# A change to a kernel

A Trainium2 kernel in Tile. Each change is traced through the code before it is run; then its result is given, and at the end why.

## The inputs

From the reference program:

~~~python
D_MODEL = 1024
BATCH = 1
SEQ = 256
DEPTH = 2
CTX_LEN = 256
GRID_W = 64
A_HEADS = 4
A_HEAD_DIM = 64
A_WIDTH = A_HEADS * 2 * A_HEAD_DIM
G_HEADS = 4
G_KEY_DIM = 128
G_VAL_DIM = 128
G_QK_WIDTH = G_HEADS * G_KEY_DIM
G_V_WIDTH = G_HEADS * G_VAL_DIM
CONV_K = 5
CHUNK = 64
N_EXPERTS = 16
N_GROUPS = 4
EXPERTS_PER_GROUP = N_EXPERTS // N_GROUPS
TOP_K = 2
GROUP_SCORE_TOPK = 2
D_EXPERT = 512
MOE_BLOCK = 256
Q_BLOCK = 128
ROPE_BASE = 10000.0
EPS = 1e-6
IN_SIZES = (A_WIDTH, A_WIDTH, A_WIDTH, 2 * G_QK_WIDTH + G_V_WIDTH, G_V_WIDTH, 2 * G_HEADS, 2 * G_HEADS, 2 * D_MODEL)
IN_OFFSETS = tuple(sum(IN_SIZES[:i + 1]) for i in range(len(IN_SIZES) - 1))
N_IN = sum(IN_SIZES)
kernel_name = 'hybrid_diffattn_gdn_moe_dit'
~~~

The reference program's inputs, by name, type and shape:

~~~text
x: float32 [1, 256, 1024]
c: float32 [1, 1024]
ctx: float32 [1, 256, 1024]
c_ctx: float32 [1024]
mod_w: float32 [2, 1024, 6144]
mod_b: float32 [2, 6144]
w_in: float32 [2, 1024, 5648]
conv_w: float32 [2, 5, 1536]
lam_q1: float32 [2, 64]
lam_k1: float32 [2, 64]
lam_q2: float32 [2, 64]
lam_k2: float32 [2, 64]
subln_g: float32 [2, 128]
a_log: float32 [2, 2, 4]
dt_bias: float32 [2, 2, 4]
onorm_g: float32 [2, 128]
w_pa: float32 [2, 512, 1024]
w_pb: float32 [2, 512, 1024]
w_o: float32 [2, 1024, 1024]
ln1_g: float32 [2, 1024]
ln1_b: float32 [2, 1024]
router_w: float32 [1024, 16]
router_b: float32 [16]
w_exp1: float32 [2, 16, 1024, 512]
w_exp3: float32 [2, 16, 1024, 512]
w_exp2: float32 [2, 16, 512, 1024]
ln2_g: float32 [2, 1024]
ln2_b: float32 [2, 1024]
~~~

## The kernel

This version passes the check below. Parts that the changes do not touch are left out, as marked.

~~~python
import math
from collections import deque
from contextlib import ExitStack
import numpy as np
import concourse.bass as bass
import concourse.tile as tile
from concourse import mybir
from concourse._compat import with_exitstack
F32 = mybir.dt.float32
F32R = mybir.dt.float32r
BF = mybir.dt.bfloat16
I32 = mybir.dt.int32
AF = mybir.ActivationFunctionType
OP = mybir.AluOpType
# ... lines 15 to 17 left out
D = 1024
NTOK = 512
SEQ_LAT = 256
EPS = 1e-6
ALPHA = 4.0 ** 0.25
NEXP = 16
CAP = 128
BIG = 1.0e30
# ... lines 26 to 31 stand in the diff
    blk = {}
    blk["ident"] = (r == c)
    blk["perm"] = (r == (c ^ 16))
# ... lines 35 to 38 left out
    a, half, fr = (p // 32) % 2, (p // 16) % 2, p % 16
# ... lines 40 to 48 left out
    blk["capP"] = np.concatenate([np.where(c >= r, 0, -BIG), np.where(c <= r, 0, -BIG)], 1)
    blk["lev"] = np.concatenate([(r // (2 * b) == c // (2 * b)) & ((r // b) % 2 == 0) & ((c // b) % 2 == 1)
                                 for b in (16, 32, 64)], 1)
    q = p % 32
    blk["sel2"] = (q[:, None] == np.arange(2)[None, :])
# ... lines 54 to 59 stand in the diff
        n += v.shape[1]
# ... lines 61 to 67 stand in the diff
    names = [chr(97 + i) for i in range(len(dims))]
    return ap.rearrange(f"p ({' '.join(names)}) -> p {' '.join(names)}",
                        **{k: d for k, d in zip(names[:-1], dims[:-1])})
def bc(ap, n):
    return ap[:, :, None].to_broadcast([128, ap.shape[1], n])
def width(ap):
    return math.prod(ap.shape[1:])
# ... lines 75 to 77 left out
    def v(self, *dims, o=0):
        return shaped(self.tile[:, o:o + math.prod(dims)], dims)
    def r(self, *dims, o=0):
        return self.v(*dims, o=o).bitcast(F32R)
class Event:
    def __init__(self, name=""):
        self.on, self.name = False, name
# ... lines 85 to 96 left out
class Scheduler:
# ... lines 98 to 100 left out
        self.slots = {}
        self.limit, self.count = {}, {}
# ... lines 103 to 110 left out
        self.slots[kind] = [list(range(n)), width_]
# ... lines 112 to 123 left out
    def give(self, b):
        self.slots[b.kind][0].append(b.k)
        self.count[b.cls] -= 1
    def spans(self, ap):
        name = ap.tensor.name
        key = self.phys.get(name, name)
        size = 2 if ap.dtype == BF else 4
        dims = ap.ap
# ... lines 132 to 156 left out
        key, a, b = self.spans(ap)
# ... lines 158 to 164 left out
    def rec(self, opts, outs, ins, nbytes=0):
        if self.cur is None:
            opts[0][2]()
            return
        self.cur.q.append(Op(opts, outs, ins, nbytes))
# ... lines 170 to 174 left out
    def free(self, *bufs):
        for b in bufs:
            self.then(lambda b=b: self.give(b))
    def set(self, ev):
        def f():
            ev.on = True
        self.then(f)
    def spawn(self, gen, prio, name=""):
        s = Strand(gen, prio, name)
        self.strands.append(s)
        return s
# ... lines 186 to 279 left out
def tile_kernel(ctx, tc, x_in, c_in, ctx_in, cctx_in, mod_w, mod_b, w_in, conv_w, lam_q1, lam_k1, lam_q2,
# ... lines 281 to 283 left out
    V, S, G, PE = nc.vector, nc.scalar, nc.gpsimd, nc.tensor
    ctx.enter_context(tc.manual_schedule())
    sb = ctx.enter_context(tc.tile_pool(name="sb", bufs=1))
    pp = ctx.enter_context(tc.tile_pool(name="pp", bufs=1, space=PSUM))
    dp = ctx.enter_context(tc.tile_pool(name="dp", bufs=1, space=DRAM))
    h_dram = dp.tile([NTOK, D], F32, name="h_dram")
    y_dram = dp.tile([2 * NTOK, D], F32, name="y_dram")
    x_dram = dp.tile([SEQ_LAT, D], F32, name="x_dram")
# ... lines 292 to 298 left out
        return sb.tile([128, sizes[kind]], F32, name=f"{kind}{k}", tag=f"{kind}{k}", bufs=1)
    SC = Scheduler(make)
# ... lines 301 to 305 left out
    def in_psum(ap):
        return SC.phys.get(ap.tensor.name, "")[:1] == ("bank",)
    def aps(*xs):
        return [x for x in xs if x is not None and not isinstance(x, (int, float))]
    def mm(o, a, b, start, stop):
        n = width(b)
        t = n / 2400 if b.dtype == BF or (b.dtype == F32R and n >= 256) else n / 600
        SC.rec([("PE", max(t, 0.03) + 0.003,
                 lambda: PE.matmul(o, a, b, start=start, stop=stop, skip_group_check=True))], [o], [a, b])
    def mm3(o, a, b, start, stop):
        mm(o, a[0], b[0], start, False)
        mm(o, a[0], b[1], False, False)
        mm(o, a[1], b[0], False, stop)
# ... lines 319 to 321 left out
    def dve(n, ps, r=1.0):
        return 0.065 + n * 0.00104 * (1.0 if ps else r) + (0.06 if ps else 0.0)
    def act(o, a, f=AF.Copy, bias=0.0, scale=1.0, accum_out=None):
        if f == AF.Copy and (not isinstance(bias, float) or not isinstance(scale, float)):
            f = AF.Identity
        k = {} if accum_out is None else {"accum_out": accum_out}
        SC.rec([("ACT", 0.19 + width(o) * 0.00084, lambda: S.activation(o, a, f, bias=bias, scale=scale, **k))],
               aps(o, accum_out), aps(a, bias, scale))
    def cpy(o, a):
        SC.rec([("ACT", 0.19 + width(o) * 0.00084, lambda: S.activation(o, a, AF.Copy, bias=0.0, scale=1.0)),
                ("DVE", dve(width(o), in_psum(a), 0.5), lambda: V.tensor_copy(o, a))], [o], [a])
    def tt(o, a, b, op, e="DVE"):
        opts = [("DVE", dve(width(o), in_psum(a) or in_psum(b)), lambda: V.tensor_tensor(out=o, in0=a, in1=b, op=op)),
                ("POOL", 0.1 + width(o) * 0.00218, lambda: G.tensor_tensor(out=o, in0=a, in1=b, op=op))]
        SC.rec({"DVE": opts[:1], "POOL": opts[1:], "ANY": opts}[e], [o], [a, b])
    def ts(o, a, s1, op0, s2=None, op1=None):
        if op1 is None:
            f = lambda: V.tensor_scalar(o, a, s1, None, op0=op0)
# ... lines 340 to 345 stand in the diff
                 lambda: V.scalar_tensor_tensor(o, a, s, b, op0=op0, op1=op1, **k))],
               aps(o, accum_out), aps(a, s, b))
    def vcopy(o, a):
        SC.rec([("DVE", dve(width(o), in_psum(a), 0.5), lambda: V.tensor_copy(o, a))], [o], [a])
    def vset(o, x, e="DVE"):
# ... lines 351 to 353 left out
        SC.rec([("DVE", dve(width(a), in_psum(a)), lambda: V.tensor_reduce(out=o, in_=a, axis=AX.X, op=op, **k))],
               [o], [a])
    def recip(o, a):
        SC.rec([("DVE", dve(width(o), False), lambda: V.reciprocal(o, a))], [o], [a])
    def dma(o, a, q="SP"):
        eng = {"SP": nc.sync, "POOL": G, "ACT": S}[q]
        SC.rec([(q, 1.0 if q == "POOL" else 0.1, lambda: eng.dma_start(o, a))], [o], [a],
               nbytes=4 * math.prod(o.shape))
    def dram(t, off, ap):
        return bass.AP(tensor=t.tensor, offset=t.offset + off, ap=ap)
    def split(h, lo, a):
        cpy(h, a)
        tt(lo, a, h.bitcast(F32), OP.subtract)
    def rsqrt(y, a, scale, z):
        ts(a, a, scale, OP.mult, EPS, OP.add)
        ts(y.bitcast(I32), a.bitcast(I32), 1, OP.arith_shift_right)
        ts(y.bitcast(I32), y.bitcast(I32), -1.0, OP.mult, float(0x5F3759DF), OP.add)
        for _ in range(3):
# ... lines 372 to 378 stand in the diff
            a = xs[:, i * 512:(i + 1) * 512]
            o = s6[:, i, :]
# ... lines 381 to 403 stand in the diff
    lev = shaped(K["lev"], (3, 128))
    capP = shaped(K["capP"], (2, 128))
    ones = sb.tile([128, 128], F32, name="ones")
    V.memset(ones, 1.0)
    ones_bf = sb.tile([128, 128], BF, name="ones_bf")
    V.memset(ones_bf, 1.0)
    modc = sb.tile([128, 2, 2, 8, 2], F32, name="modc")
    csil = sb.tile([128, 8, 32], F32, name="csil")
    rw = sb.tile([128, 8, 32], F32, name="rw")
    V.memset(rw, 0.0)
    rb = sb.tile([128, 16], F32, name="rb")
    lncols = sb.tile([128, 16], F32, name="lncols")
    stream = []
# ... lines 417 to 510 stand in the diff
    for key in mod_order:
        mod_ev[key] = Event(f"mod{key}")
    def start():
        cr = yield "t5"
# ... lines 515 to 521 left out
        act(th, b0, AF.Tanh, scale=0.5)
        ts(th, th, 0.5, OP.mult, 0.5, OP.add)
# ... lines 524 to 529 stand in the diff
        vset(zt.v(512), 0.0)
# ... lines 531 to 549 stand in the diff
            kind, half = i // 2, i % 2
            if kind < 2:
                bk = b.v(4, 2)
                for j in range(4):
                    mm(bk[:, j, :], part[:, j * 128:(j + 1) * 128], K["sel2"], True, False)
                    mm(bk[:, j, :], br[:, j * 128:(j + 1) * 128], ones[0:1, 0:2], False, True)
                ts(modc[:, l, kind, half * 4:half * 4 + 4, :], bk, float(kind), OP.add)
            else:
                bk = b.v(512)
# ... lines 559 to 572 left out
        Y = Layer()
        Y.l, Y.last = l, l == 1
        Y.n0 = 256 if l else 0
        Y.ntk = 512 - Y.n0
        Y.tiles = (2, 3) if l else (0, 1, 2, 3)
        Y.streams = (0,) if l else (0, 1)
        Y.x_ev = [Event(f"x{t}") for t in range(4)]
        Y.h_ev = [Event("h_ctx"), Event("h_lat")]
# ... lines 581 to 589 left out
        Y.x = yield ("page", "page")
# ... lines 591 to 593 left out
    def vectors(Y):
# ... lines 595 to 597 left out
        cb2 = yield "tiny"
        Y.vec, Y.cols = vb, (cb_, cb2)
# ... lines 600 to 603 left out
        for i, t in enumerate((lam_q1, lam_k1, lam_q2, lam_k2)):
            dma(vv[:, 128 + 64 * i:192 + 64 * i], dram(t, l * 64, [[0, 128], [1, 64]]), "POOL")
        dma(vv[:, 384:392], dram(a_log, l * 8, [[0, 128], [1, 8]]), "POOL")
        dma(vv[:, 392:400], dram(dt_bias, l * 8, [[0, 128], [1, 8]]), "POOL")
        tr(b.v(62), vv[:62, 0:128], ident[:62, :62])
# ... lines 609 to 615 stand in the diff
            return cb_.v(32)[:, i:i + 1] if i < 32 else cb2.v(32)[:, i - 32:i - 31]
        Y.cw = cw
        Y.sub_c, Y.on_c = cb2.v(32)[:, 28:29], cb2.v(32)[:, 29:30]
# ... lines 619 to 623 left out
        Y.nlam = vv[:, 402:403]
        tt(Y.nlam, lam[:, 1:2], lam[:, 0:1], OP.subtract)
        ts(Y.nlam, Y.nlam, -lam_init, OP.add)
        Y.nega = vv[:, 404:412]
        act(Y.nega, vv[:, 384:392], AF.Exp)
        ts(Y.nega, Y.nega, -1.0, OP.mult)
        Y.dtb = vv[:, 392:400]
        SC.set(Y.vec_ev)
# ... lines 632 to 640 stand in the diff
            for s in range(2):
                tt(sc[:, :, s], modc[:, 1, 1, :, s], lncols[:, 8:16], OP.mult)
                tt(modc[:, 1, 0, :, s], modc[:, 1, 0, :, s], sc[:, :, s], OP.add)
                tt(modc[:, 1, 1, :, s], modc[:, 1, 1, :, s], lncols[:, 0:8], OP.mult)
            SC.free(w)
        SC.set(Y.hpages_ev)
    def make_h(Y, seg):
        yield Y.hpages_ev
        l, s = Y.l, 1 - seg
# ... lines 650 to 664 stand in the diff
            SC.free(tmp)
        SC.set(Y.h_ev[seg])
        if l == 1:
            for i in (2 * seg, 2 * seg + 1):
                yield Y.prev.comb_ev[i]
# ... lines 670 to 684 stand in the diff
        Y.ktok, Y.vtok = Y.ktb.v(4, 4, 128), Y.vtb.v(4, 4, 128)
        Y.gv = Y.gb.v(16, 32)
        Y.rn = Y.gv[:, 12:14, 0:16].rearrange("p k (t h) -> p k t h", t=4)
        Y.sqb = yield "bank"
        Y.sqs = Y.sqb.v(2, 4, 4)
        SC.set(Y.gdn_ev)
    def conv_worker(Y, jobs):
        l = Y.l
        yield Y.gdn_ev
        yield Y.vec_ev
# ... lines 695 to 734 stand in the diff
        for hd in range(4):
            yield Y.conv_ev[part, hd]
        w, w2 = yield ("tiny", "tiny")
        o = 8 if Y.last and part == 0 else 0
        sq, z = w.v(16)[:, o:], w2.v(16)[:, o:]
        vcopy(sq, Y.sqs[:, 1 - part].rearrange("p a b -> p (a b)")[:, o:])
        rsqrt(Y.gv[:, 13 - part, o:16], sq, 1.0, z)
        SC.free(w, w2)
        if part == 0:
            SC.free(Y.sqb)
            ts(Y.gv[:, 13, o:16], Y.gv[:, 13, o:16], 128.0 ** -0.5, OP.mult)
            SC.set(Y.q_ev)
            return
        for hd in range(4):
            b = yield "bank"
# ... lines 750 to 755 left out
            for t in range(4):
                tr(b.v(4, 128)[:, t, :], kh[:, t, :])
            cpy(Y.ktok[:, :, hd, :], b.v(4, 128))
            SC.free(b)
        SC.set(Y.k_norm_ev)
    def decay_gates(Y):
        l = Y.l
        yield Y.gdn_ev
        yield Y.vec_ev
# ... lines 765 to 771 stand in the diff
        SC.free(b)
        b = yield "bank"
# ... lines 774 to 776 left out
        gv = Y.gv
        def g8(i):
            return shaped(gv[:, i, :], (4, 8))
        X, U, Z2, Z3, SP, BETA, GC, EGC, GT, EGL, KD_, NBE = (g8(i) for i in range(12))
        Y.KB, Y.BETA, Y.GC, Y.EGC, Y.EGL, Y.KD, Y.NBE = X, BETA, GC, EGC, EGL, KD_, NBE
# ... lines 782 to 788 left out
        act(U, U, AF.Exp, scale=-1.0)
# ... lines 790 to 803 left out
        bk = b.v(64)
# ... lines 805 to 826 left out
        for hd in range(4):
# ... lines 828 to 831 left out
        Y.pt = {}
# ... lines 833 to 836 left out
    def build(Y, t):
# ... lines 838 to 840 left out
        gk = yield "bank"
        for hd in range(4):
            kk = Y.kq(hd)[:, t, 0, :]
            mm(gk.v(4, 128)[:, hd], kk, kk, True, True)
        for d in range(2):
            A = Y.pt[t].v(4, 128, o=512 * d)
# ... lines 847 to 880 left out
    def double(Y, groups):
        for t, d in groups:
            si = t // 2
            yield Y.inv_ev[si]
            A, Um = Y.pt[t].v(4, 128, o=512 * d), Y.pt[t].v(4, 128, o=1024 + 512 * d)
# ... lines 886 to 936 left out
        for hd in range(4):
# ... lines 938 to 1025 left out
        Y.ybp = yield ("page", "page")
        SC.set(Y.yb_ev)
    def finish(Y, t):
# ... lines 1029 to 1034 left out
        sv, s2, rs, z = (w.v(32)[:, 4 * i:4 * i + 4] for i in range(4))
        for hd in range(4):
# ... lines 1037 to 1042 left out
        for hd in range(4):
# ... lines 1044 to 1049 left out
    def silu_z(Y):
        yield Y.h_ev[1]
        yield Y.room_ev
        Y.zb = yield "page"
        Y.zT = Y.zb.v(4, Y.ntk)
# ... lines 1055 to 1071 stand in the diff
        Y.qab, Y.kab, Y.vab = yield ("page", "page", "page")
        Y.qT, Y.kT, Y.va = Y.qab.v(4, Y.ntk), Y.kab.v(4, 512), Y.vab.v(4, 512)
        Y.att_n = 0
        SC.set(Y.att_ev)
    def att_worker(Y, jobs):
        yield Y.att_ev
        l = Y.l
        while jobs:
            key, i = jobs.pop(0)
            yield Y.h_ev[1]
# ... lines 1082 to 1104 stand in the diff
                b = yield "bank"
                mm(b.v(256), K["perm"], lat, True, True)
                tt(tmp.v(256), b.v(256), K["sin"], OP.mult)
# ... lines 1108 to 1112 left out
    def attend(Y, jobs):
        yield Y.att_ev
        for key in ("qa", "ka", "va"):
            for i in range(4):
                yield Y.att_j[key, i]
        n0 = Y.n0
        while jobs:
# ... lines 1120 to 1123 left out
            ss, rs, z = wa[:, 16:20], wa[:, 20:24], wa[:, 24:28]
# ... lines 1125 to 1168 left out
        Y.yap = yield ("page", "page")
# ... lines 1170 to 1175 left out
    def merge(Y):
        l, n0, ntk = Y.l, Y.n0, Y.ntk
# ... lines 1178 to 1180 left out
        for br in ("a", "b"):
            if br == "b":
# ... lines 1183 to 1185 left out
                SC.free(Y.zb, Y.ob, Y.gb)
                Y.mH = yield ("page", "page")
                Y.mL = yield ("page", "page")
# ... lines 1189 to 1204 stand in the diff
                if br == "a":
                    stt(mT(i), sg, 1.0, pb, OP.add, OP.mult)
                else:
                    stt(sg, sg, 1.0, pb, OP.add, OP.mult)
# ... lines 1209 to 1217 left out
        Y.xt = yield ("page", "page")
# ... lines 1219 to 1221 left out
        Y.gr = yield "page"
# ... lines 1223 to 1225 left out
    def out_proj(Y):
        l, n0 = Y.l, Y.n0
        yield Y.merged_ev
        yield Y.xin_ev
        limits(2, 8)
# ... lines 1231 to 1237 stand in the diff
            for i in range(4):
# ... lines 1239 to 1245 stand in the diff
                stt(xt[:, c], xt[:, c], ALPHA, tmp.v(256), OP.mult, OP.add)
                SC.free(tmp)
# ... lines 1248 to 1255 stand in the diff
        Y.lnb = yield "page"
        lg, lb = Y.lnb.v(2, D)[:, 0], Y.lnb.v(2, D)[:, 1]
        rows(lg, ln1_g, l)
        rows(lb, ln1_b, l)
        Y.mr = {}
        for s in Y.streams:
            Y.mr[s] = yield "page"
        for s in Y.streams:
# ... lines 1264 to 1266 left out
            tmp = yield "t5"
# ... lines 1268 to 1273 left out
        Y.sco = yield "bank"
        SC.set(Y.rows_ev)
    def moe_in(Y, i):
        t = Y.tiles[i]
        yield Y.wo_ev[t]
        xt = Y.xt[t // 2].v(2, D)[:, t % 2]
# ... lines 1280 to 1285 left out
        for hf in range(2):
            hb, hc, b = yield ("t5", "t5", "bank")
            perm = hb.v(4, 128).rearrange("p j q -> p q j")
            def half(v):
# ... lines 1290 to 1306 left out
        tt(xt, xt, Y.lnb.v(2, D)[:, 0], OP.mult, "POOL")
        tt(xt, xt, Y.lnb.v(2, D)[:, 1], OP.add, "POOL")
        SC.set(Y.res_ev[i])
    def moe_free(Y):
# ... lines 1311 to 1317 stand in the diff
        xs = yield ("page", "page")
        Y.xs = [xs[i // 2].v(1024, o=(i % 2) * 1024) for i in range(4)]
        Y.xsp = xs
        Y.ysp = yield "page"
# ... lines 1322 to 1325 left out
        Y.rt = yield "page"
# ... lines 1327 to 1379 left out
        Y.codes_i, Y.toks_i, Y.RK, Y.rh = codes_i, toks_i, RK, rh
        for e0 in range(0, NEXP, 4):
            b, ot, ot2 = yield ("bank", "t5", "t5")
            bk = b.v(16, 2)
# ... lines 1384 to 1397 left out
        Y.wts = wts
# ... lines 1399 to 1410 left out
        Y.more_i = more_i
# ... lines 1412 to 1428 left out
    def expert_in(Y):
        for e in range(NEXP):
            yield Y.xs_ev[e]
            xp = yield "xp"
            xh, xl = (xp.r(8, 128, o=o) for o in (0, 1024))
# ... lines 1434 to 1441 left out
    def expert_up(Y):
        l = Y.l
        for e in range(NEXP):
            yield Y.xT_ev[e]
            xp = Y.xp.pop(e)
            xh, xl = (xp.r(8, 128, o=o) for o in (0, 1024))
            bs = []
# ... lines 1449 to 1460 stand in the diff
    def expert_mid(Y):
        for e in range(NEXP):
            yield Y.up_ev[e]
            bs = Y.up.pop(e)
# ... lines 1465 to 1475 left out
    def expert_down(Y):
        l = Y.l
        for e in range(NEXP):
# ... lines 1479 to 1492 stand in the diff
    def expert_out(Y):
        nt = len(Y.tiles)
        for e in range(NEXP):
            yield Y.down_ev[e]
            ys = Y.ys.pop(e)
# ... lines 1498 to 1510 left out
    def overflow(Y):
        l, nt = Y.l, len(Y.tiles)
        wp = [SC.take("page") for _ in range(2)]
# ... lines 1514 to 1573 left out
    def ln_columns():
        cr, b = yield ("t5", "bank")
        dma(cr.v(512)[:8, :128], dram(ln2_g, 0, [[128, 8], [1, 128]]), "POOL")
        dma(cr.v(512)[8:16, :128], dram(ln2_b, 0, [[128, 8], [1, 128]]), "POOL")
        tr(b.v(16), cr.v(512)[:16, :128], ident[:16, :16])
        vcopy(lncols, b.v(16))
# ... lines 1580 to 1585 stand in the diff
        for s in Y.streams:
            yield from mod_rows(Y.gr2.v(2, D)[:, s], Y.l, 5, s)
        SC.set(Y.crows_ev)
    def combine(Y, Z, i):
        t = Y.tiles[i]
        yp = yield "page"
        y2 = yp.v(2, D)
        dma(yp.v(2048), y_dram[i * 256:(i + 1) * 256, :].rearrange("(p k) d -> p (k d)", k=2), ("SP", "ACT")[i % 2])
        yield Y.crows_ev
        xt = Y.xt[t // 2].v(2, D)[:, t % 2]
        act(y2[:, 0], y2[:, 0], AF.Identity, scale=Y.wts[:, i, 0:1])
        stt(y2[:, 0], y2[:, 1], Y.wts[:, i, 1:2], y2[:, 0], OP.mult, OP.add)
# ... lines 1598 to 1616 stand in the diff
        for i in range(len(Y.tiles)):
            yield Y.comb_ev[i]
        SC.free(Y.lnb2, Y.gr2)
    def open_layer(Y):
        R4, R2 = range(4), range(2)
        Y.q_ev = Event("q")
        Y.pt_ev = [Event(f"pt{i}") for i in R2]
        Y.blk_ev = [Event(f"blk{i}") for i in R4]
        Y.inv_ev = [Event(f"inv{i}") for i in R2]
# ... lines 1626 to 1629 left out
        Y.att_t = [Event(f"att{t}") for t in R4]
        Y.att_j = {(k, i): Event(f"{k}{i}") for k in ("qa", "ka", "va") for i in R4}
        Y.xp, Y.up, Y.mid, Y.ys = {}, {}, {}, {}
        for n in ("code", "xs", "xT", "up", "mid", "down"):
            setattr(Y, n + "_ev", [Event(f"{n}{e}") for e in range(NEXP)])
        Y.crows_ev = Event("crows")
        Y.conv_ev = {(p, h): Event(f"conv{p}{h}") for p in range(3) for h in range(4)}
        Y.scat = []
        sp = SC.spawn
# ... lines 1639 to 1642 left out
        sp(vectors(Y), 2, "vec")
        sp(h_pages(Y), 2, "hp")
        for seg in R2:
            sp(make_h(Y, seg), 2, f"h{seg}")
# ... lines 1647 to 1653 stand in the diff
        sp(norms(Y, 0), 4, "normq")
        sp(chunk_pages(Y), 2.7, "pt")
        for t in R4:
            sp(build(Y, t), 2.7 + .01 * t, f"build{t}")
        for si in R2:
            sp(invert(Y, si), 2.2 + .1 * si, f"inv{si}")
            a = 2 * si
            sp(double(Y, [(a, 0), (a + 1, 0)]), 2.75 + .02 * si, f"dbl{si}f")
# ... lines 1662 to 1679 left out
        sp(out_proj(Y), 6.9, "wo")
        sp(moe_rows(Y), 7, "rows")
        for i in range(len(Y.tiles)):
            sp(moe_in(Y, i), 6 + .01 * i, f"min{i}")
# ... lines 1684 to 1714 stand in the diff
        'router_b', 'w_exp1', 'w_exp3', 'w_exp2', 'ln2_g', 'ln2_b']
_OUTS = [((1, 256, 1024), 'float32')]
def kernel(**inputs):
# ... lines 1718 to 1722 left out
    for name in _INS + ['consts']:
        a = C_ARR if name == 'consts' else np.ascontiguousarray(inputs[name])
        arrays[f"in_{name}_dram"] = a
        args.append(nc.dram_tensor(f"in_{name}_dram", a.shape, mybir.dt.from_np(a.dtype), kind="ExternalInput").ap())
    for i, (shape, dtype) in enumerate(_OUTS):
        dt = mybir.dt.from_np(np.dtype(dtype))
        args.append(nc.dram_tensor(f"out_{i}_dram", shape, dt, kind="ExternalOutput").ap())
# ... lines 1730 to 1733 left out
~~~

## The check

Each version is built for the chip and then run in the instruction-level simulator with its race detector on. The run must end, and the outputs must be finite and agree with the reference within bounds. A version can fail by a data race, a semaphore race, a deadlock, NaN or inf, wrong values, a read of memory that it has not written, or a refusal by the build. The simulator fills memory that was never written with NaN and refuses most reads of bytes that still belong to an earlier tile. Tile gives a tile its slot at its first write; tiles of one tag take their slots in the order in which the code first writes them, while other ready work may be reordered; a deadlock over slots is found when the kernel is built. The race detector takes semaphore waits and drains, with what follows from them, as order. Queue order serves between TensorE's matmuls and transposes, except in the row-tile case below; on another engine it does not order a compute instruction's write after an earlier compute instruction's read, whatever the distance. It also counts as data races, when nothing orders them, two engines on one PSUM bank and 32-partition quadrant, reads included; two matmuls from different row tiles of one tiling mode into one bank and quadrant; and two Pool instructions in which different Q7 cores both read or both write the same 16 partitions, the cores being counted from each operand's start partition. A wait on an engine's compute instruction covers its earlier compute instructions. Most reads of SBUF or PSUM bytes last written under another tensor's name are refused, padding included.

## Change 1, to the kernel above

~~~diff
--- before.py
+++ after.py
@@ -26,6 +26,7 @@
 G_MIN = -120.0
 N_PAGE, N_T5, N_TINY, N_BANK = 20, 16, 14, 8
 SHARED = {"raw": "page", "hl": "page", "xp": "page"}
+C_BF = ("lev", "triS", "iota1", "capA", "capP")
 def const_layout():
     p = np.arange(128)
     r, c = p[:, None], p[None, :]
@@ -54,6 +55,7 @@
     blk["selR"] = (q[:, None] == np.arange(16)[None, :])
     blk["p2"] = (2 * p)[:, None]
     blk["pref"] = np.broadcast_to(16 - np.arange(16)[None, :], (128, 16))
+    blk = dict(sorted(blk.items(), key=lambda kv: kv[0] not in C_BF))
     off, n = {}, 0
     for k, v in blk.items():
         off[k] = (n, v.shape[1])
@@ -61,7 +63,6 @@
     arr = np.concatenate([np.asarray(v, np.float32) for v in blk.values()], 1)
     return off, np.ascontiguousarray(arr)
 C_OFF, C_ARR = const_layout()
-C_BF = ("lev", "triS", "iota1", "capA", "capP")
 def shaped(ap, dims):
     if len(dims) == 1:
         return ap
@@ -340,6 +341,10 @@
         else:
             f = lambda: V.tensor_scalar(o, a, s1, s2, op0=op0, op1=op1)
         SC.rec([("DVE", dve(width(o), in_psum(a), 0.5), f)], [o], aps(a, s1, s2))
+    def affine(o, a, s, b):
+        SC.rec([("ACT", 0.19 + width(o) * 0.00084, lambda: S.activation(o, a, AF.Identity, bias=b, scale=s)),
+                ("DVE", dve(width(o), in_psum(a), 0.5),
+                 lambda: V.tensor_scalar(o, a, s, b, op0=OP.mult, op1=OP.add))], [o], [a, s, b])
     def stt(o, a, s, b, op0, op1, accum_out=None):
         k = {} if accum_out is None else {"accum_out": accum_out}
         SC.rec([("DVE", dve(width(o), in_psum(a) or in_psum(b)),
@@ -372,7 +377,7 @@
             tt(z, a, y, OP.mult)
             stt(z, z, -0.5, y, OP.mult, OP.mult)
             stt(y, z, 1.5, y, OP.add, OP.mult)
-    def normalize(xs, w):
+    def moments(xs, w):
         s6 = shaped(w[:, 0:12], (2, 6))
         mv, rs, z = w[:, 12:14], w[:, 14:15], w[:, 15:16]
         for i in range(2):
@@ -381,23 +386,20 @@
             SC.rec([("DVE", dve(512, False), lambda o=o, a=a: V.bn_stats(o, a))], [o], [a])
         SC.rec([("DVE", 0.08, lambda: V.bn_aggr(mv, s6))], [mv], [s6])
         rsqrt(rs, mv[:, 1:2], 1.0, z)
-        ts(xs, xs, mv[:, 0:1], OP.subtract, rs, OP.mult)
+        return mv[:, 0:1], rs
+    def normalize(xs, w):
+        mu, rs = moments(xs, w)
+        ts(xs, xs, mu, OP.subtract, rs, OP.mult)
     K = {}
     nfl = sum(n for k, (o, n) in C_OFF.items() if k not in C_BF)
     nbf = sum(n for k, (o, n) in C_OFF.items() if k in C_BF)
     cf = sb.tile([128, nfl], F32, name="cf")
     cb = sb.tile([128, nbf], BF, name="cb")
-    fo = bo = 0
     stage = SC.take("page")
+    S.dma_start(stage.v(nbf), consts_in[:, :nbf])
+    S.dma_start(cf, consts_in[:, nbf:])
     for k, (o, n) in C_OFF.items():
-        if k in C_BF:
-            S.dma_start(stage.v(nbf)[:, bo:bo + n], consts_in[:, o:o + n])
-            K[k] = cb[:, bo:bo + n]
-            bo += n
-        else:
-            S.dma_start(cf[:, fo:fo + n], consts_in[:, o:o + n])
-            K[k] = cf[:, fo:fo + n]
-            fo += n
+        K[k] = cb[:, o:o + n] if k in C_BF else cf[:, o - nbf:o - nbf + n]
     V.tensor_copy(cb, stage.v(nbf))
     SC.give(stage)
     ident = K["ident"]
@@ -417,94 +419,119 @@
     shapes, uses = {}, {}
     raw_p, raw_ev, parts, parts_ev = {}, {}, {}, {}
     def add(key, k, n, sp, t, off, rs, ks, n_uses=1):
-        shapes[key], uses[key] = (k, n), n_uses
-        raw_ev[key], parts_ev[key] = Event(f"raw{key}"), Event(f"parts{key}")
+        raw_ev[key] = Event(f"raw{key}")
+        halves = [] if sp is None else [0] if sp == "" else [0, 1]
+        dims = (k, n // 2) if sp == "n" else (k // 2, n) if sp == "k" else (k, n)
+        for p in halves:
+            shapes[key, p], uses[key, p], parts_ev[key, p] = dims, n_uses, Event(f"parts{key}{p}")
         if ks == n:
             src = dram(t, off, [[rs, 128], [1, k * n]])
         else:
             src = dram(t, off, [[rs, 128], [ks, k], [1, n]])
-        stream.append((key, src, sp, (k * n,) if ks == n else (k, n)))
+        stream.append((key, src, sp, (k, n), ks == n, halves))
     def loader():
-        for key, src, _, dims in stream:
+        for key, src, _, dims, flat, _ in stream:
             b = yield "raw"
-            dma(b.v(*dims), src)
+            dma(b.v(math.prod(dims)) if flat else b.v(*dims), src)
             raw_p[key] = b
             SC.set(raw_ev[key])
     def splitter():
-        for key, _, sp, _ in stream:
-            if not sp:
+        for key, _, sp, (k, n), _, halves in stream:
+            if sp is None:
                 continue
             yield raw_ev[key]
-            H, L = yield ("hl", "hl")
-            n = math.prod(shapes[key])
             b = raw_p.pop(key)
-            for o in range(0, n, 1024):
-                m = min(1024, n - o)
-                split(H.r(m, o=o), L.r(m, o=o), b.v(m, o=o))
-            SC.free(b)
-            parts[key] = (H, L)
-            SC.set(parts_ev[key])
-    def wget(key):
-        yield parts_ev[key]
-        return [x.r(*shapes[key]) for x in parts[key]]
-    def wdone(key):
+            for p in halves:
+                w = yield "hl"
+                src = b.v(k, n)
+                if sp == "n":
+                    src = src[:, :, p * (n // 2):(p + 1) * (n // 2)]
+                elif sp == "k":
+                    src = src[:, p * (k // 2):(p + 1) * (k // 2), :]
+                split(w.r(*shapes[key, p]), w.r(*shapes[key, p], o=1024), src)
+                if p == halves[-1]:
+                    SC.free(b)
+                parts[key, p] = w
+                SC.set(parts_ev[key, p])
+    def wget(key, p=0):
+        yield parts_ev[key, p]
+        return [parts[key, p].r(*shapes[key, p], o=o) for o in (0, 1024)]
+    def wdone(key, p=0):
         def f():
-            uses[key] -= 1
-            if not uses[key]:
-                for b in parts.pop(key):
-                    SC.give(b)
+            uses[key, p] -= 1
+            if not uses[key, p]:
+                SC.give(parts.pop((key, p)))
         SC.then(f)
     NI = w_in.shape[2]
-    def add_win(l, key, c0, n=256, n_uses=1):
-        add((l,) + key, 8, n, True, w_in, l * D * NI + c0, NI, 128 * NI, n_uses)
+    def add_win(l, key, c0, n=256, sp="n", n_uses=1):
+        add((l,) + key, 8, n, sp, w_in, l * D * NI + c0, NI, 128 * NI, n_uses)
     mod_order = []
-    def mods(l, a, b):
-        for i in range(a, b):
+    def mods(l, *which):
+        for i in which:
             mod_order.append((l, i))
             for r in range(2):
-                add((l, "mod", i, r), 4, 512, False, mod_w, l * D * 6144 + r * 512 * 6144 + i * 512, 6144,
+                add((l, "mod", i, r), 4, 512, None, mod_w, l * D * 6144 + r * 512 * 6144 + i * 512, 6144,
                     128 * 6144)
-    def add_w4(l, key, t, half):
-        add((l, key, half), 4, 512, True, t, l * 512 * D + half * 512, D, 128 * D)
-    mods(0, 0, 4)
-    for l in range(2):
-        later = [(0, i) for i in range(4, 12)] + [(1, i) for i in range(4)] if l == 0 else \
-            [(1, i) for i in range(4, 12)]
-        def some(n):
-            for _ in range(n):
-                if later:
-                    a, b = later.pop(0)
-                    mods(a, b, b + 1)
-        add_win(l, ("ab",), 3584, 16)
-        for key, c0 in (("gk", 2048), ("gv", 2560), ("gq", 1536)):
-            for i in range(2):
-                add_win(l, (key, i), c0 + 256 * i, n_uses=2)
-        for key, c0 in (("qa", 0), ("ka", 512), ("va", 1024), ("z", 3072)):
-            for i in range(2):
-                add_win(l, (key, i), c0 + 256 * i, n_uses=4 if key == "va" else 2)
-                some(1)
-        for br, gate0, wp in (("a", 3600, w_pa), ("b", 4624, w_pb)):
-            for i in range(4):
-                add_win(l, ("g" + br, i), gate0 + 256 * i, n_uses=2)
-                if i % 2 == 0:
-                    add_w4(l, "p" + br, wp, i // 2)
-                    some(1)
-                    uses[(l, "p" + br, i // 2)] = 4
-        some(12)
-        for i in range(4):
-            add((l, "wo", i), 8, 256, True, w_o, l * D * D + 256 * i, D, 128 * D)
+    COLS = {"gk": 2048, "gv": 2560, "gq": 1536, "qa": 0, "ka": 512, "va": 1024, "z": 3072, "ga": 3600, "gb": 4624}
+    def win(l, *keys):
+        for key in keys:
+            if key == "ab":
+                add_win(l, ("ab",), 3584, 16, "")
+            elif key[0] == "p":
+                half = int(key[-1])
+                add((l, key[:2], half), 4, 512, "n", w_pa if key[1] == "a" else w_pb, l * 512 * D + half * 512, D,
+                    128 * D, 2)
+            else:
+                i, key = int(key[-1]), key[:-1]
+                add_win(l, (key, i), COLS[key] + 256 * i, sp="k" if key == "va" else "n", n_uses=4 if key == "va" else 1)
+    def moe_units(l):
         for e in range(NEXP + 1):
             if e < NEXP:
                 for nm, t in (("w1", w_exp1), ("w3", w_exp3)):
                     for i in range(2):
-                        add((l, nm, e, i), 4, 512, True, t, (l * NEXP + e) * 1024 * 512 + i * 2048, 4096, 512)
+                        add((l, nm, e, i), 4, 512, "k", t, (l * NEXP + e) * 1024 * 512 + i * 2048, 4096, 512)
             if e:
                 for i in range(2):
-                    add((l, "w2", e - 1, i), 2, 1024, True, w_exp2, (l * NEXP + e - 1) * 512 * 1024 + i * 2048, 4096,
+                    add((l, "w2", e - 1, i), 2, 1024, "k", w_exp2, (l * NEXP + e - 1) * 512 * 1024 + i * 2048, 4096,
                         1024)
-    def limits(raw, hl):
+    def wo_units(l):
+        for i in range(4):
+            add((l, "wo", i), 8, 256, "k", w_o, l * D * D + 256 * i, D, 128 * D)
+    mods(0, 0, 2, 1, 3)
+    win(0, "ab", "gk0", "gk1", "gv0", "gv1", "gq0", "gq1", "qa0", "qa1")
+    mods(0, 4)
+    win(0, "ka0", "ka1")
+    mods(0, 5)
+    win(0, "va0", "va1")
+    mods(0, 6)
+    win(0, "z0", "z1")
+    mods(0, 7)
+    for br in "ab":
+        win(0, f"p{br}0", f"g{br}0")
+        mods(0, 8 if br == "a" else 10)
+        win(0, f"g{br}1", f"p{br}1", f"g{br}2")
+        mods(0, 9 if br == "a" else 11)
+        win(0, f"g{br}3")
+    wo_units(0)
+    moe_units(0)
+    mods(1, 0, 2, 1, 3)
+    win(1, "gq0", "gq1", "ab", "gk0")
+    mods(1, 4, 5, 6, 7)
+    win(1, "gk1", "gv0", "gv1", "qa0", "qa1")
+    mods(1, 8)
+    win(1, "ka0", "ka1")
+    mods(1, 9)
+    win(1, "va0", "va1")
+    mods(1, 10)
+    win(1, "z0", "z1")
+    mods(1, 11)
+    for br in "ab":
+        win(1, f"p{br}0", f"g{br}0", f"g{br}1", f"p{br}1", f"g{br}2", f"g{br}3")
+    wo_units(1)
+    moe_units(1)
+    def limits(raw, hl, xp=0):
         def f():
-            SC.limit["raw"], SC.limit["hl"] = raw, hl
+            SC.limit.update(raw=raw, hl=hl, xp=xp, page=N_PAGE - raw - hl - xp)
         SC.then(f)
     csil_ev = Event("csil")
     mod_ev = {}
@@ -524,6 +551,8 @@
         tt(csil[:, :, :2].rearrange("p k s -> p s k"), shaped(b0, (2, 8)), shaped(th, (2, 8)), OP.mult)
         SC.free(cr, b, w)
         SC.set(csil_ev)
+    def later():
+        yield A.h_ev[0]
         dma(rw[:, :, :16], dram(router_w, 0, [[128, 128], [16, 8], [1, 16]]), "POOL")
         dma(rb, dram(router_b, 0, [[0, 128], [1, 16]]), "POOL")
         zt = yield "t5"
@@ -531,19 +560,23 @@
         for i in range(8):
             dma(inv_dram[i // 4][:, (i % 4) * 512:(i % 4) * 512 + 512], zt.v(512), "POOL")
         SC.free(zt)
+        yield A.vec_ev
+        yield from ln_columns()
     def modulation():
         yield csil_ev
         for l, i in mod_order:
+            yield raw_ev[(l, "mod", i, 0)]
+            b = yield "bank"
+            bk = b.v(512)
             for r in range(2):
                 yield raw_ev[(l, "mod", i, r)]
-            br_, pt_, b = yield ("t5", "t5", "bank")
-            br, part, bk = br_.v(512)[0:1, :], pt_.v(512), b.v(512)
-            dma(br_.v(512)[0:2, :], dram(mod_b, l * 6144 + i * 512, [[0, 2], [1, 512]]))
-            for r in range(2):
                 W = raw_p.pop((l, "mod", i, r))
                 for j in range(4):
                     mm(bk[32 * j:32 * j + 32, :], csil[:, 4 * r + j, :], W.v(4, 512)[:, j, :], r == 0, r == 1)
                 SC.free(W)
+            br_, pt_ = yield ("t5", "t5")
+            br, part = br_.v(512)[0:1, :], pt_.v(512)
+            dma(br_.v(512)[0:2, :], dram(mod_b, l * 6144 + i * 512, [[0, 2], [1, 512]]))
             cpy(part, bk)
             SC.free(b)
             b = yield "bank"
@@ -609,7 +642,7 @@
         ts(cb_.v(32), b.v(62)[:, :32], 0.5, OP.mult)
         ts(cb2.v(28), b.v(62)[:, 32:60], 0.5, OP.mult)
         ts(cb2.v(32)[:, 28:29], b.v(62)[:, 60:61], 1.0 - lam_init, OP.mult)
-        vcopy(cb2.v(32)[:, 29:30], b.v(62)[:, 61:62])
+        ts(cb2.v(32)[:, 29:30], b.v(62)[:, 61:62], 0.5, OP.mult)
         SC.free(b)
         def cw(tap, ch):
             i = tap * 12 + ch
@@ -632,9 +665,9 @@
     def h_pages(Y):
         Y.hH = yield ("page", "page")
         Y.hL = yield ("page", "page")
-        for i in range(4):
-            yield mod_ev[(Y.l, i)]
         if Y.l == 1:
+            for i in range(4):
+                yield mod_ev[(1, i)]
             yield ln_ev
             w = yield "tiny"
             sc = w.v(8, 2)
@@ -650,15 +683,16 @@
         for t in (2 * seg, 2 * seg + 1):
             yield Y.x_ev[t]
         for k in range(0, 8, 2):
-            b = yield "bank"
-            tmp = yield "t5"
+            yield mod_ev[l, k // 4]
+            yield mod_ev[l, 2 + k // 4]
+            tmp, b = yield ("t5", "bank")
             p, h = b.v(2, 256), tmp.v(2, 256)
             for kk in range(2):
                 for i in range(2):
                     tr(p[:, kk, i * 128:(i + 1) * 128],
                        Y.x[seg].v(2, D)[:, i, (k + kk) * 128:(k + kk + 1) * 128])
             for kk in range(2):
-                ts(h[:, kk], p[:, kk], modc[:, l, 1, k + kk, s:s + 1], OP.mult, modc[:, l, 0, k + kk, s:s + 1], OP.add)
+                affine(h[:, kk], p[:, kk], modc[:, l, 1, k + kk, s:s + 1], modc[:, l, 0, k + kk, s:s + 1])
             SC.free(b)
             hh, hl = (pg[k // 4].r(4, 512)[:, k % 4:k % 4 + 2, seg * 256:seg * 256 + 256] for pg in (Y.hH, Y.hL))
             split(hh, hl, h)
@@ -670,15 +704,15 @@
         SC.free(Y.x[seg])
     def hpart(Y, k):
         return [pg[k // 4].r(4, 512)[:, k % 4] for pg in (Y.hH, Y.hL)]
-    def proj_T(Y, b, W, c0, n0, m=128):
+    def proj_T(Y, b, W, n0, m=128):
         for k in range(8):
-            mm3(b[:m, n0:512], [w[:, k, c0:c0 + m] for w in W], [x[:, n0:512] for x in hpart(Y, k)], k == 0, k == 7)
+            mm3(b[:m, n0:512], [w[:, k, :] for w in W], [x[:, n0:512] for x in hpart(Y, k)], k == 0, k == 7)
     def gdn_begin(Y):
         yield Y.h_ev[1]
+        limits(2, 4)
         kq = yield ("page", "page")
         Y.kqp = kq
         Y.ktb, Y.vtb = yield ("page", "page")
-        limits(2, 4)
         Y.gb, s0, s1 = yield ("t5", "t5", "t5")
         Y.Sb = (s0, s1)
         Y.kq = lambda hd: kq[hd // 2].v(2, 4, 2, 128)[:, hd % 2]
@@ -695,40 +729,41 @@
         while jobs:
             part, hd = jobs.pop(0)
             key = (l, ("gq", "gk", "gv")[part], hd // 2)
-            W = yield from wget(key)
+            W = yield from wget(key, hd % 2)
             s0 = 1 if Y.last and part == 0 else 0
             if s0 == 0:
                 yield Y.h_ev[0]
             ns = 2 - s0
-            a_, t_, b = yield ("t5", "t5", "bank")
-            proj_T(Y, b.v(512), W, (hd % 2) * 128, s0 * 256)
-            wdone(key)
+            a_, b = yield ("t5", "bank")
+            proj_T(Y, b.v(512), W, s0 * 256)
+            wdone(key, hd % 2)
             ch = part * 4 + hd
-            src = b.v(2, 256)[:, s0:]
-            acc_, th_ = a_.v(512)[:, s0 * 256:], t_.v(512)[:, s0 * 256:]
+            src, th_ = b.v(2, 256)[:, s0:], b.v(512)[:, s0 * 256:]
+            acc_ = a_.v(512)[:, s0 * 256:]
             acc = shaped(acc_, (ns, 256))
             act(acc, src, AF.Identity, scale=Y.cw(2, ch))
             for tap in (0, 1, 3, 4):
                 d = tap - 2
                 lo, hi = max(0, -d), 256 - max(0, d)
                 stt(acc[:, :, lo:hi], src[:, :, lo + d:hi + d], Y.cw(tap, ch), acc[:, :, lo:hi], OP.mult, OP.add)
-            SC.free(b)
             act(th_, acc_, AF.Tanh)
             a4, th4 = shaped(acc_, (2 * ns, 128)), shaped(th_, (2 * ns, 128))
             if part < 2:
                 dst = Y.kq(hd)[:, 2 * s0:, 1 - part, :]
                 stt(dst, th4, 1.0, a4, OP.add, OP.mult)
-                act(th4, dst, AF.Square)
+                SC.free(b)
+                act(a4, dst, AF.Square)
                 for t in range(2 * ns):
-                    mm(Y.sqs[:, 1 - part, 2 * s0 + t, hd:hd + 1], th4[:, t, :], ones[:, 0:1], True, True)
+                    mm(Y.sqs[:, 1 - part, 2 * s0 + t, hd:hd + 1], a4[:, t, :], ones[:, 0:1], True, True)
             else:
                 stt(acc_, th_, 1.0, acc_, OP.add, OP.mult)
+                SC.free(b)
                 tb = yield "bank"
                 for t in range(4):
                     tr(tb.v(4, 128)[:, t, :], a4[:, t, :])
                 cpy(Y.vtok[:, :, hd, :], tb.v(4, 128))
                 SC.free(tb)
-            SC.free(a_, t_)
+            SC.free(a_)
             SC.set(Y.conv_ev[part, hd])
     def norms(Y, part):
         yield Y.gdn_ev
@@ -765,7 +800,7 @@
         yield Y.h_ev[0]
         W = yield from wget((l, "ab"))
         ab_, b = yield ("t5", "bank")
-        proj_T(Y, b.v(512), W, 0, 0, 16)
+        proj_T(Y, b.v(512), W, 0, 16)
         wdone((l, "ab"))
         ab = ab_.v(512)
         cpy(ab[:16, :], b.v(512)[:16, :])
@@ -1055,17 +1090,15 @@
         n0, ntk = Y.n0, Y.ntk
         for hd in range(4):
             key = (Y.l, "z", hd // 2)
-            W = yield from wget(key)
+            W = yield from wget(key, hd % 2)
             if n0 == 0:
                 yield Y.h_ev[0]
-            ta, tb, b = yield ("t5", "t5", "bank")
-            proj_T(Y, b.v(512), W, (hd % 2) * 128, n0)
-            wdone(key)
-            act(ta.v(ntk), b.v(512)[:, n0:], AF.Tanh, scale=0.5)
-            act(tb.v(ntk), b.v(512)[:, n0:], scale=0.5)
+            b = yield "bank"
+            proj_T(Y, b.v(512), W, n0)
+            wdone(key, hd % 2)
+            act(Y.zT[:, hd, :], b.v(512)[:, n0:], AF.Tanh, scale=0.5)
+            stt(Y.zT[:, hd, :], Y.zT[:, hd, :], 1.0, b.v(512)[:, n0:], OP.add, OP.mult)
             SC.free(b)
-            stt(Y.zT[:, hd, :], ta.v(ntk), 1.0, tb.v(ntk), OP.add, OP.mult)
-            SC.free(ta, tb)
         SC.set(Y.z_ev)
     def att_begin(Y):
         yield Y.gdn_ev
@@ -1082,23 +1115,25 @@
             if key == "va":
                 for c in range(2):
                     W = yield from wget((l, key, c))
+                    W2 = yield from wget((l, key, c), 1)
                     if i < 2:
                         yield Y.h_ev[0]
                     b = yield "bank"
                     for k in range(8):
-                        mm3(b.v(256), [x[:, i * 128:(i + 1) * 128] for x in hpart(Y, k)], [w[:, k, :] for w in W],
-                            k == 0, k == 7)
+                        mm3(b.v(256), [x[:, i * 128:(i + 1) * 128] for x in hpart(Y, k)],
+                            [w[:, k % 4, :] for w in (W, W2)[k // 4]], k == 0, k == 7)
                     wdone((l, key, c))
+                    wdone((l, key, c), 1)
                     cpy(Y.va[:, i, c * 256:(c + 1) * 256], b.v(256))
                     SC.free(b)
             else:
                 dst, m0 = (Y.qT, Y.n0) if key == "qa" else (Y.kT, 0)
-                W = yield from wget((l, key, i // 2))
+                W = yield from wget((l, key, i // 2), i % 2)
                 if m0 == 0:
                     yield Y.h_ev[0]
                 tmp, b = yield ("t5", "bank")
-                proj_T(Y, b.v(512), W, (i % 2) * 128, m0)
-                wdone((l, key, i // 2))
+                proj_T(Y, b.v(512), W, m0)
+                wdone((l, key, i // 2), i % 2)
                 cpy(dst[:, i, :], b.v(512)[:, m0:])
                 SC.free(b)
                 lat = dst[:, i, 256 - m0:]
@@ -1189,16 +1224,16 @@
             yp = Y.yap if br == "a" else Y.ybp
             y = [p.r(4, ntk) for p in yp]
             for i in range(8):
-                Wg = yield from wget((l, "g" + br, i // 2))
-                Wp = yield from wget((l, "p" + br, i // 4))
+                Wg = yield from wget((l, "g" + br, i // 2), i % 2)
+                Wp = yield from wget((l, "p" + br, i // 4), (i % 4) // 2)
                 sg_, bg, bp = yield ("t5", "bank", "bank")
-                proj_T(Y, bg.v(512), Wg, (i % 2) * 128, n0)
-                wdone((l, "g" + br, i // 2))
+                proj_T(Y, bg.v(512), Wg, n0)
+                wdone((l, "g" + br, i // 2), i % 2)
                 pb = bp.v(512)[:, :ntk]
                 for k in range(4):
-                    mm3(pb, [w[:, k, (i % 4) * 128:(i % 4 + 1) * 128] for w in Wp], [x[:, k, :] for x in y],
+                    mm3(pb, [w[:, k, (i % 2) * 128:(i % 2 + 1) * 128] for w in Wp], [x[:, k, :] for x in y],
                         k == 0, k == 3)
-                wdone((l, "p" + br, i // 4))
+                wdone((l, "p" + br, i // 4), (i % 4) // 2)
                 sg = sg_.v(ntk)
                 act(sg, bg.v(512)[:, n0:], AF.Tanh, scale=0.5)
                 SC.free(bg)
@@ -1231,7 +1266,8 @@
         Wo = []
         for i in range(4):
             W = yield from wget((l, "wo", i))
-            Wo.append(W)
+            W2 = yield from wget((l, "wo", i), 1)
+            Wo.append((W, W2))
         for t in Y.tiles:
             tk = slice(t * 128 - n0, (t + 1) * 128 - n0)
             xt = Y.xt[t // 2].v(2, D)[:, t % 2]
@@ -1239,7 +1275,7 @@
                 tmp, b = yield ("t5", "bank")
                 for k in range(8):
                     mm3(b.v(256), [p[k // 4].r(4, Y.ntk)[:, k % 4, tk] for p in (Y.mH, Y.mL)],
-                        [w[:, k, :] for w in Wo[i]], k == 0, k == 7)
+                        [w[:, k % 4, :] for w in Wo[i][k // 4]], k == 0, k == 7)
                 c = slice(i * 256, (i + 1) * 256)
                 tt(tmp.v(256), b.v(256), Y.gr.v(2, D)[:, 1 if t < 2 else 0, c], OP.mult)
                 SC.free(b)
@@ -1248,8 +1284,9 @@
             SC.set(Y.wo_ev[t])
         for i in range(4):
             wdone((l, "wo", i))
+            wdone((l, "wo", i), 1)
         SC.free(*Y.mH, *Y.mL, Y.gr)
-        limits(3, 6)
+        limits(3, 6, 2)
     def moe_rows(Y):
         l = Y.l
         yield Y.merged_ev
@@ -1311,7 +1348,7 @@
         for i in range(len(Y.tiles)):
             yield Y.res_ev[i]
         SC.free(Y.lnb, *Y.mr.values())
-        limits(6, 6)
+        limits(6, 6, 2)
     def route(Y):
         l, nt = Y.l, len(Y.tiles)
         yield Y.wo_ev[3]
@@ -1449,12 +1486,12 @@
             for nm in ("w1", "w3"):
                 b = yield "bank"
                 bs.append(b)
-                for i in range(2):
-                    W = yield from wget((l, nm, e, i))
-                    for j in range(4):
-                        mm3(b.v(512), [x[:, 4 * i + j, :] for x in (xh, xl)], [w[:, j, :] for w in W],
-                            i == 0 and j == 0, i == 1 and j == 3)
-                    wdone((l, nm, e, i))
+                for i in range(4):
+                    W = yield from wget((l, nm, e, i // 2), i % 2)
+                    for j in range(2):
+                        k = 2 * i + j
+                        mm3(b.v(512), [x[:, k, :] for x in (xh, xl)], [w[:, j, :] for w in W], k == 0, k == 7)
+                    wdone((l, nm, e, i // 2), i % 2)
             SC.free(xp)
             Y.up[e] = bs
             SC.set(Y.up_ev[e])
@@ -1479,14 +1516,12 @@
             yield Y.mid_ev[e]
             g = Y.mid.pop(e)
             ys = yield ("bank", "bank")
-            for i in range(2):
-                W = yield from wget((l, "w2", e, i))
-                for j in range(2):
-                    k = 2 * i + j
-                    for n in range(2):
-                        mm3(ys[n].v(512), [x.r(4, 128)[:, k] for x in g],
-                            [w[:, j, n * 512:(n + 1) * 512] for w in W], k == 0, k == 3)
-                wdone((l, "w2", e, i))
+            for k in range(4):
+                W = yield from wget((l, "w2", e, k // 2), k % 2)
+                for n in range(2):
+                    mm3(ys[n].v(512), [x.r(4, 128)[:, k] for x in g], [w[:, 0, n * 512:(n + 1) * 512] for w in W],
+                        k == 0, k == 3)
+                wdone((l, "w2", e, k // 2), k % 2)
             SC.free(*g)
             Y.ys[e] = ys
             SC.set(Y.down_ev[e])
@@ -1580,6 +1615,8 @@
         SC.free(cr, b)
         SC.set(ln_ev)
     def combine_rows(Y):
+        yield Y.down_ev[NEXP - 4]
+        limits(4, 6, 2)
         Y.lnb2, Y.gr2 = yield ("page", "page")
         rows(Y.lnb2.v(2, D)[:, 0], ln2_g, Y.l)
         rows(Y.lnb2.v(2, D)[:, 1], ln2_b, Y.l)
@@ -1598,19 +1635,23 @@
         tt(y2[:, 0], y2[:, 0], Y.gr2.v(2, D)[:, 1 if t < 2 else 0], OP.mult)
         stt(xt, xt, ALPHA, y2[:, 0], OP.mult, OP.add)
         w = yield "tiny"
-        normalize(xt, w.v(32))
+        lg, lb = Y.lnb2.v(2, D)[:, 0], Y.lnb2.v(2, D)[:, 1]
+        if Y.last:
+            mu, rs = moments(xt, w.v(32))
+            for o in range(0, D, 512):
+                c = slice(o, o + 512)
+                stt(xt[:, c], xt[:, c], mu, lg[:, c], OP.subtract, OP.mult)
+                stt(xt[:, c], xt[:, c], rs, lb[:, c], OP.mult, OP.add)
+                dma(dram(out, (t - 2) * 128 * D + o, [[D, 128], [1, 512]]), xt[:, c], ("SP", "ACT")[o // 512])
+        else:
+            normalize(xt, w.v(32))
+            SC.set(Z.x_ev[t])
+            if t >= 2:
+                xo = y2[:, 1]
+                tt(xo, xt, lg, OP.mult, "POOL")
+                tt(xo, xo, lb, OP.add, "POOL")
+                dma(x_dram[(t - 2) * 128:(t - 1) * 128, :], xo, "POOL")
         SC.free(w)
-        if Z is not None:
-            SC.set(Z.x_ev[t])
-        if t >= 2:
-            e = "DVE" if Y.last else "POOL"
-            xo = y2[:, 1]
-            tt(xo, xt, Y.lnb2.v(2, D)[:, 0], OP.mult, e)
-            tt(xo, xo, Y.lnb2.v(2, D)[:, 1], OP.add, e)
-            if Y.last:
-                dma(dram(out, (t - 2) * 128 * D, [[D, 128], [1, D]]), xo)
-            else:
-                dma(x_dram[(t - 2) * 128:(t - 1) * 128, :], xo, "POOL")
         SC.free(yp)
         SC.set(Y.comb_ev[i])
     def combine_end(Y):
@@ -1647,7 +1688,7 @@
         sp(gdn_begin(Y), 2, "gdn")
         sp(o_page(), 2, "o")
         sp(decay_gates(Y), 2.5, "ab")
-        jobs = [(1, h) for h in R4] + [(2, h) for h in R4] + [(0, h) for h in R4]
+        jobs = [(p, h) for p in ((0, 1, 2) if Y.last else (1, 2, 0)) for h in R4]
         for i in range(3):
             sp(conv_worker(Y, jobs), 3 + i * .01, f"conv{i}")
         sp(norms(Y, 1), 2.6, "normk")
@@ -1684,31 +1725,31 @@
         sp(moe_free(Y), 6, "mfree")
         sp(route(Y), -1, "route")
         sp(gathers(Y), 4, "gather")
+        sp(combine_rows(Y), 5, "crows")
         return [sp(expert_in(Y), 6.8, "expX"), sp(expert_up(Y), 7, "expU"), sp(expert_mid(Y), 6.5, "expM"),
                 sp(expert_down(Y), 6.9, "expD"), sp(expert_out(Y), 6.5, "expY")]
     A, B = new_layer(0), new_layer(1)
-    SC.limit["raw"], SC.limit["hl"], SC.limit["xp"] = 4, 4, 2
+    limits(6, 4)
     SC.spawn(start(), 0, "start")
     SC.spawn(loader(), 0, "loader")
     SC.spawn(splitter(), 1, "splitter")
     SC.spawn(modulation(), 1.5, "mods")
     SC.spawn(load_x(A), 0, "x")
+    SC.spawn(later(), 2, "later")
     ex = open_layer(A)
     SC.run(ex)
     overflow(A)
-    SC.limit["raw"], SC.limit["hl"] = 2, 4
-    SC.spawn(ln_columns(), 1, "ln")
     B.prev = A
-    SC.spawn(combine_rows(A), 1, "crows")
+    limits(4, 4)
     B.x = A.xt
-    for i in range(4):
-        SC.spawn(combine(A, B, i), 2, f"comb{i}")
+    for n, i in enumerate((2, 3, 0, 1)):
+        SC.spawn(combine(A, B, i), 1.5 + .01 * n, f"comb{i}")
     SC.spawn(combine_end(A), 2, "cend")
     ex = open_layer(B)
     SC.run(ex)
     overflow(B)
-    fin = [SC.spawn(combine_rows(B), 1, "crows")]
-    fin += [SC.spawn(combine(B, None, i), 2, f"comb{i}") for i in range(2)]
+    limits(2, 2)
+    fin = [SC.spawn(combine(B, None, i), 2, f"comb{i}") for i in range(2)]
     SC.run(fin)
 _INS = ['x', 'c', 'ctx', 'c_ctx', 'mod_w', 'mod_b', 'w_in', 'conv_w', 'lam_q1', 'lam_k1', 'lam_q2', 'lam_k2',
         'subln_g', 'a_log', 'dt_bias', 'onorm_g', 'w_pa', 'w_pb', 'w_o', 'ln1_g', 'ln1_b', 'router_w',
~~~

### Trace

1. Hunks in order.
 - `C_BF` moves up, `blk` is sorted bf keys first, and the constants load in two DMAs into `stage` and `cf`.
 - `affine` is new (ACT or DVE). `normalize` splits into `moments` plus one `ts`.
 - Weights: `add`, `splitter`, `wget` and `wdone` work on halves, with H at 0 and L at 1024 of one "hl" page. The stream order is rewritten, and `limits` also sets `xp` and `page`.
 - `later` takes the router loads, the `inv_dram` zeroing and `ln_columns`. `modulation` takes its bank earlier.
 - `on_c` is halved. `make_h` waits per mod half. `proj_T` loses `c0`.
 - `conv_worker` puts the tanh in its PSUM bank. `silu_z` writes `zT` directly.
 - att, merge, `wo` and the experts index halves. `combine_rows` moves into the layer. `combine` writes the last output in halves.
 - `open_layer`: `jobs = [(p, h) for p in ((0, 1, 2) if Y.last else (1, 2, 0)) for h in R4]`.

2. Constants. The sort is stable and `C_OFF` is built after it, so bf keys occupy 0..nbf and the others start at nbf. `cf[:, o - nbf:o - nbf + n]` therefore matches `consts_in[:, nbf:]`. `V.tensor_copy(cb, stage.v(nbf))` follows the DMA. Closed.

3. Half shapes. z: (8,256) with "n" gives (8,128) = 1024 floats. pa: (4,512) gives (4,256). va: (8,256) with "k" gives (4,256). wo is the same. w1: (2,512). w2: (1,1024). ab: "" gives (8,16) and one half. Each fits at 0 and at 1024 of the 2048 floats that `Y.zb.v(4, Y.ntk)` shows a page to hold.
 Up projection: old k = 4i + j; new unit i//2, half i%2, `k = 2 * i + j`. For i = 3, j = 1, k = 7, the last row. Down: k = 3 is unit 1, half 1. Merge at i = 6: unit 1, half 1, columns 0..127 of it, which is column 256 of the unit, as before. These indices agree.

4. Use counts. gk and z halves are each fetched once (`hd // 2`, `hd % 2`); count 1. A p half serves two values of i; count 2. va halves serve four tiles; count 4. wo 1, w1 and w2 1. va0 and va1 together need four hl pages, and the limit is 4. Merge at i = 0 needs pa0 half 0 and ga0 half 0; the stream yields pa0 (2) and ga0 (2), four pages. At i = 4 it needs pa1 and ga2, again four. No starvation from these counts.

5. `modulation` holds a bank while waiting for r = 1. `SC.free(W)` on r = 0 returns a raw slot, and r = 1 is the next stream item, so the loader can serve it. `mod_order` is appended in stream order 0, 2, 1, 3. `make_h` at k = 4 waits for mods 1 and 3, which write columns 4..7 of shift and scale. Closed.

6. The tanh in PSUM: `act(th_, acc_, AF.Tanh)` overwrites `src` after the four taps have read it. ACT writes fp32, which the Trainium skill's PSUM page permits. `stt(dst, th4, 1.0, a4, ...)` has one PSUM tensor input, within that page's limit of one. `SC.free(b)` comes after the `stt`. In `silu_z`, (1 + tanh) is multiplied by z rather than z/2, and the 0.5 on `on_c` compensates; the lines that use `on_c` are left out.

7. The new job order. Does anything rely on q being last? The square sums of both parts share one bank: `Y.sqb = yield "bank"`, `Y.sqs = Y.sqb.v(2, 4, 4)`. Conv writes `Y.sqs[:, 1 - part, ...]`, so q goes to row 1 and k to row 0. `norms` waits only for its own part: `yield Y.gdn_ev`, then `yield Y.conv_ev[part, hd]` for four heads. The hunk ends at line 734 with `yield Y.gdn_ev` and line 735 is the loop, so no hidden line lies between.
 Then `if part == 0: SC.free(Y.sqb)`. In layer 0 the order k, v, q puts the k sums well ahead of that free. In layer 1 the order is q, k, v.

8. Layer 1 by hand. Three workers pop (0,0), (0,1), (0,2), then (0,3). The four q events are set. `norms(Y, 0)` copies row 1 of `sqs`, runs `rsqrt`, and its `SC.free` calls `give(b)`, which does `self.slots[b.kind][0].append(b.k)`. The bank number is now free for any taker. The jobs (1,0)..(1,3) still have to run `mm(Y.sqs[:, 1 - part, 2 * s0 + t, hd:hd + 1], ...)`, and `norms(Y, 1)` still has to run `vcopy(sq, Y.sqs[:, 0] ...)`.

9. Can the k jobs all finish before q's free? The stream for layer 1 is `"gq0", "gq1", "ab", "gk0"`, then `mods(1, 4, 5, 6, 7)`, then `"gk1"`. Between gk0 and gk1 lie eight raw loads of 4×512 floats per partition, 1 MiB each, and `loader` goes in order with raw limit 2 after `gdn_begin`. So heads 2 and 3 of k come long after q's short normalisation. Nothing makes `norms(Y, 0)` wait for k.

10. Is the bank taken again meanwhile? Each of the four modulation units takes a bank for the sums and another for the columns. `decay_gates` takes more, as does each k conv job. The pool is `N_BANK` = 8. The line that picks the slot is left out, but this many takes over eight numbers makes reuse of the returned one very likely under first-in or last-in choice.

11. What follows on reuse. `make` returns a tile with `tag=f"{kind}{k}"`, `bufs=1`; the line shown is for SBUF, and `SC.phys` maps tensor names to ("bank", k), so a bank take likewise appears to give a new tile in one slot. The new tile's first write comes in the code before the k matmuls into the old `sqb` tile. That write needs the slot released; the release depends on every accessor of the old tile, including `sqs` matmuls and the k `vcopy` issued later. PE work after the waiting write sits behind it in program order, so the old tile's matmuls cannot come first. That is a cycle over one slot, found at the build.

12. If the slot were handed over regardless, `vcopy(sq, Y.sqs[:, 0])` could read bytes last written under another name and be refused. That is the second candidate, met only after a successful build.

13. Remaining places. `later` loads `rw` after layer 0's `h_ev[0]`, well before routing. `combine` with `Y.last` applies (x − mu)·g, then ·rs + b, which equals the old formula. `combine_rows` waits for `down_ev[12]`. Page totals under the new limit cannot be formed because the page waits are left out.

14. Weighing. The index changes hold. The job order in layer 1 frees `sqb` before k's sums are written, and it does so on any likely schedule. The forecast is a slot cycle at the build, with a refused stale read as the alternative.

Verdict before the run: it deadlocks (chance of passing: 6 in 100).

### Result

The version deadlocked.

~~~text
DeadlockException: Deadlock detected!
Tile page1_8990 (needed by I-8991, InstDMACopy from kernel.py::365) is waiting for a slot of tag 'page1' (without tag= or offset=, a tile's tag is its name) of pool 'sb' (bufs=1); all of that tag's slots are held by page1_8921.
Tile bank7_8963 (needed by I-8975, InstMatmult from kernel.py::315) is waiting for a slot of tag 'bank7' (without tag= or offset=, a tile's tag is its name) of pool 'pp' (bufs=1); all of that tag's slots are held by bank7_8396.
If the tiles on a line above must be live at the same time, raise bufs= for their tag or give some of them another tag.
  line 1771, in kernel: with _tile.TileContext(nc) as tc:
~~~

## Trying a fix

Steps 8 and 11 found it: `bank7_8396` matches the early-freed `Y.sqb`, and `I-8975`, a matmul, waits for its slot as `bank7_8963`. The `page1` line is likely downstream. The release must follow both square-sum reads, whichever part finishes last.

~~~diff
--- before.py
+++ after.py
@@ -722,4 +722,5 @@
         Y.sqb = yield "bank"
         Y.sqs = Y.sqb.v(2, 4, 4)
+        Y.sq_left = 2
         SC.set(Y.gdn_ev)
     def conv_worker(Y, jobs):
@@ -776,6 +777,10 @@
         rsqrt(Y.gv[:, 13 - part, o:16], sq, 1.0, z)
         SC.free(w, w2)
+        def sq_done():
+            Y.sq_left -= 1
+            if not Y.sq_left:
+                SC.give(Y.sqb)
+        SC.then(sq_done)
         if part == 0:
-            SC.free(Y.sqb)
             ts(Y.gv[:, 13, o:16], Y.gv[:, 13, o:16], 128.0 ** -0.5, OP.mult)
             SC.set(Y.q_ev)
~~~

Each `norms` strand counts down after its own `vcopy` is issued, and only the second gives the bank back, so no new tile enters it before the k matmuls and their read. Both job orders are served. In layer 1 the bank is held until k is done, leaving seven for the modulation and conv strands, much as in layer 0. The main risk is a second fault, over pages or values, hidden so far by the build stop. Chance of passing: 80 in 100.

The patched version passed the check.

The pass bears out that the early give of `Y.sqb` set off the deadlock, and the `page1` wait went with it; the patched version was not run on a chip. The countdown cures the fault for the check and keeps both job orders. That a function given to `SC.then` runs only after the operations recorded before it in its strand rests on lines that are left out. It gives up the early return: in layer 1 the bank stays taken until the k sums are read. A separate strand that waits for `Y.q_ev` and `Y.k_norm_ev` could hold the free instead.

## Why change 1 failed

The rule that decides comes from the code and the message: where `manual_schedule` fixes each engine's order, the scheduler should give a slot number back only once the last access to its tile has been issued, because the next tile on that tag waits for a release that depends on every such access, and an access issued later can sit behind the waiting write in program order. The access need not have finished, since Tile itself makes the next tile wait for that. Before the change the order k, v, q protected the lines: the k sums ran well ahead of `if part == 0: SC.free(Y.sqb)`, so the q path was in practice the last user, although no wait made it so.

On a chip. The build stops while the instructions are being ordered, so no program exists and nothing reaches a chip.

The trace in hindsight. Steps 7 to 11 decided it: one shared bank, freed by q alone, with q moved ahead of k. One detail of step 10 is false: units 4 to 7 have `kind` 2 or 3, so their second bank is not for the columns but is the 512-wide `bk = b.v(512)` of the else branch; the count of two banks per unit stands. The eight loads of 4×512 floats, 1 MiB each, recount rightly, but `limits(2, 4)` comes only in `gdn_begin`. Before that `limits(4, 4)` holds and the loader may run ahead, so the "long after" of step 9 is not shown by these loads alone. Step 8 claims more than it shows in saying that all four k heads remain; step 9 narrows this to heads 2 and 3, which suffice. Step 10 rested on the left-out slot choice, and step 11 on the bank branch of `make`, also left out. The message settles that a bank was held in this way but does not name it as `Y.sqb`; that rests on the patched version, in which only the give of this bank differs. The refused read of step 12 was not met in any run; the patched version rules it out for this bank, since the give follows the k read.

To carry over. When a change reorders jobs that share one buffer, find the single line that frees it and check that the free still follows every writer and reader in each order, here in both layers.
